# A change to a kernel

A Trainium2 kernel in raw Bass. Each change is traced through the code before it is run; then its result is given, and at the end why.

## The inputs

From the reference program:

~~~python
D_MODEL = 1024
BATCH = 1
SEQ = 256
DEPTH = 1
HEAD_DIM = 64
MIX_WIDTH = D_MODEL
A_WIDTH = D_MODEL // 4
A_HEADS = A_WIDTH // HEAD_DIM
A_DK = HEAD_DIM
A_DV = HEAD_DIM
B_WIDTH = D_MODEL // 2
B_BLOCKS = B_WIDTH // HEAD_DIM
B_CONV = 4
LRU_C = 8.0
C_WIDTH = MIX_WIDTH - A_WIDTH - B_WIDTH
C_HEADS = C_WIDTH // HEAD_DIM
C_DV = HEAD_DIM
C_DK = C_DV // 2
C_GATE_RANK = 16
C_GATE_NORM = 16.0
CHUNK = 64
D_FF = 2688
FFN_CONV = 3
EPS = 1e-6
F_FLOOR = 1e-20
IN_SIZES = (A_HEADS * A_DK, A_HEADS * A_DK, A_HEADS * A_DV, A_HEADS * A_DV,
            B_WIDTH, B_WIDTH,
            C_HEADS * C_DK, C_HEADS * C_DK, C_WIDTH, C_WIDTH, C_GATE_RANK)
IN_SPLITS = tuple(int(s) for s in np.cumsum(IN_SIZES)[:-1])
IN_COLS = int(sum(IN_SIZES))
DEPTH_2 = 2
BLK = 128
GRID_W = 64
WIN_HEADS = 4
WIN_KV_HEADS = 2
WINDOW = 128
MLA_HEADS = 4
MLA_Q_RANK = 256
MLA_KV_RANK = 128
MLA_NOPE = 64
MLA_ROPE = 32
MLA_V = 64
AX_HEADS = 4
AX_KV_HEADS = 2
DIFF_HEADS = 4
DIFF_QK = 32
def setup_inputs(seed=0):
    out = dict(first_inputs(seed))
    for name, value in second_inputs(seed + 1).items():
        if name != "x":
            out[name + "_2"] = value
    return out
def setup_inputs(seed=0):
    import zlib
    import numpy as np
    out = dict(_drawn_inputs(seed))
    spreads = {}
    factors = {'hgrn_norm': 3.765,
     'rg_b_a': 8.0,
     'rg_b_x': 4.866,
     'gla_b_gate': 4.128,
     'gla_norm': 3.719,
     'win_sink_2': 8.0,
     'mla_q_norm_2': 8.0,
     'mla_kv_norm_2': 8.0,
     'ax_q_norm_2': 8.0,
     'ax_k_norm_2': 8.0,
     'diff_subln_2': 8.0}
    for name, (base, spread) in spreads.items():
        noise = np.random.default_rng([zlib.crc32(name.encode()), seed]).standard_normal(out[name].shape)
        drawn = base * np.exp(spread * noise) if base else spread * noise
        out[name] = jnp.asarray(drawn.astype(out[name].dtype))
    for name, factor in factors.items():
        out[name] = (out[name] * factor).astype(out[name].dtype)
    return out
~~~

## The kernel

This version passes the check below. Parts that the changes do not touch are left out, as marked.

~~~python
from contextlib import ExitStack
import numpy as np
import concourse.bass as bass
from concourse import mybir
from concourse.alu_op_type import AluOpType as ALU
F32 = mybir.dt.float32
BF16 = mybir.dt.bfloat16
I32 = mybir.dt.int32
F32R = mybir.dt.float32r
ACT = mybir.ActivationFunctionType
X = mybir.AxisListType.X
P = 128
S = 256
M = S // P
D = 1024
KD = D // P
HALF = 512
HD = 64
# ... lines 19 to 35 left out
MLA_Q, MLA_KV, MLA_KR = 512, 768, 896
AX_Q, AX_V = 928, 1312
DF_Q, DF_K, DF_V = 1440, 1696, 1952
NOPE, ROPE = 64, 32
DFF2 = 2816
FT2 = DFF2 // P
EPS2 = 1e-5
ALPHA = float((2 * LAYERS) ** 0.25)
WCOLS = 256
def constants():
# ... lines 46 to 51 left out
    win = np.where(dist <= 128, -slopes[:4, None, None] * dist, np.float32(-1e30)).astype(np.float32)
    dif = (-slopes[4:, None, None] * dist).astype(np.float32)
# ... lines 54 to 60 left out
    cm, sm = angles(pos, ROPE)
# ... lines 62 to 85 left out
def program(nc, A, C, out):
    ctx = ExitStack()
    with ctx:
# ... lines 89 to 91 left out
        bank = [ctx.enter_context(nc.psum_tensor(f"bank{i}", [P, HALF], F32)) for i in range(8)]
# ... lines 93 to 96 left out
        c_pe, c_act, c_dve, c_pool = (counter(n) for n in ("pe_steps", "act_steps", "dve_steps", "pool_steps"))
# ... lines 98 to 113 left out
        def need(eng, *marks):
            best = {}
            for c, v in marks:
                best[id(c)] = (c, max(v, best.get(id(c), (c, 0))[1]))
            for c, v in best.values():
                if v > 0:
                    eng.wait_ge(c.sem, v)
        def did(eng, ins):
            return {id(pe): c_pe, id(act): c_act, id(dve): c_dve, id(pool): c_pool}[id(eng)].tick(ins)
# ... lines 123 to 140 left out
        proj = sb("proj", [P, M, IN2])
        act32 = sb("act32", [P, 2, S])
        actTh = sb("actTh", [P, 2, S], F32R)
        actTl = sb("actTl", [P, 2, S], F32R)
        nonlin = sb("nonlin", [P, 2, S])
        conv = sb("conv", [P, 2, S])
        ident = sb("ident", [P, P])
# ... lines 148 to 154 left out
        stats = sb("stats", [P, M, 2, 6])
        mv = sb("mv", [P, M, 2])
        ms = sb("ms", [P, M])
        sd = sb("sd", [P, M])
        rs = sb("rs", [P, M])
        nmr = sb("nmr", [P, M])
        gbo = sb("gbo", [P, M, D])
        big = sb("big", [P, 12900])
# ... lines 163 to 177 left out
        def bc(ap, axis, count):
            shape = list(ap.shape)
            shape.insert(axis, count)
            return ap.unsqueeze(axis).to_broadcast(shape)
        def all_partitions(ap1d, width):
            return ap1d.rearrange("(a n) -> a n", a=1).to_broadcast([P, width])
        ring_state = {"next": 0, "staged_free": [[], []], "split_free": [[], []], "dn_staged_free": [[], []], "dn_split_free": [[], []]}
# ... lines 185 to 188 left out
        def prepare(dram, width=WCOLS):
            i = ring_state["next"]
            ring_state["next"] = 1 - i
            need(sp, *ring_state["staged_free"][i])
            v = st_gu[i][:, :].rearrange("p (k n) -> p k n", k=KD)
            ld = c_gu[i].tick(sp.dma_start(v[:, :, 0:width], dram.rearrange("(k p) n -> p k n", p=P)), 16)
            hv = hi_gu[i][:, :].rearrange("p (k n) -> p k n", k=KD)
            lv = lo_gu[i][:, :].rearrange("p (k n) -> p k n", k=KD)
            need(act, ld, *ring_state["split_free"][i])
            h = c_gu_hi[i].tick(act.activation(hv[:, :, 0:width], v[:, :, 0:width], ACT.Copy))
            need(dve, h)
# ... lines 200 to 235 stand in the diff
                ps, hi, lo = bank[b][:, 0:S], xTh[:, k, :], xTl[:, k, :]
                if bias:
                    full = act32[:, k % 2, :]
                    e = (dve, act)[k % 2]
                    need(e, t, *tmp_free[k % 2])
                    if e is dve:
                        f = did(dve, dve.tensor_scalar(full, ps, gain(k), bias(k), ALU.mult, ALU.add))
                    else:
                        f = did(act, act.activation(full, ps, ACT.Identity, scale=gain(k), bias=bias(k)))
                    freed[k % 2] = [f]
                    need(act, f)
                    h = did(act, act.activation(hi, full, ACT.Copy))
                    need(dve, h, f)
                    d = did(dve, dve.tensor_tensor(lo, full, hi.bitcast(F32), ALU.subtract))
                    tmp_free[k % 2] = (d,)
                else:
                    need(act, t)
                    h = did(act, act.activation(hi, ps, ACT.Copy, scale=gain(k)) if gain else act.activation(hi, ps, ACT.Copy))
                    need(dve, h)
                    if gain:
                        d = dve.scalar_tensor_tensor(out=lo, in0=ps, scalar=gain(k), in1=hi.bitcast(F32), op0=ALU.mult, op1=ALU.subtract)
                    else:
                        d = dve.tensor_tensor(lo, ps, hi.bitcast(F32), ALU.subtract)
                    d = did(dve, d)
                    freed[k % 2] = [d]
# ... lines 261 to 288 stand in the diff
                for m in range(M):
                    k = did(pool, pool.tensor_tensor(x[:, m, :], n[:, m, :], gb[:, 0, :], ALU.mult))
                    if bias:
                        need(pool, k)
                        k = did(pool, pool.tensor_tensor(x[:, m, :], x[:, m, :], gb[:, 1, :], ALU.add))
                done = [*done, k]
            return done
        def token_chunk(prepared, out_of, ready):
            slot, split, width, hv, lv = prepared
            need(pe, split, *ready)
            for m in range(M):
                ms_ = slice(m * P, (m + 1) * P)
# ... lines 301 to 303 left out
            ring_state["split_free"][slot] = [t]
# ... lines 305 to 329 left out
        def ffn(gate_w, up_w, down_w, tiles, ready, convolved):
# ... lines 331 to 339 left out
            def split_next(it, t, which):
                if which == "gu":
                    act.wait_ge(c_gu[t].sem, at(c_gu[t], it * 32 + 32))
                    act.wait_ge(c_up.sem, at(c_up, it * 2 + t + 1))
                    act.activation(hi_gu[t][:, :], st_gu[t][:, :], ACT.Copy).then_inc(c_gu_hi[t].sem, 1)
                    dve.wait_ge(c_gu_hi[t].sem, at(c_gu_hi[t], it + 1))
                    dve.tensor_tensor(lo_gu[t][:, :], st_gu[t][:, :], hi_gu[t][:, :].bitcast(F32), ALU.subtract).then_inc(c_gu_lo[t].sem, 1)
                else:
                    act.wait_ge(c_dn[t].sem, at(c_dn[t], it * 16 + 16))
                    act.wait_ge(c_down.sem, at(c_down, it * 2 + t + 1))
                    act.activation(hi_dn[t][:, :], st_dn[t][:, :], ACT.Copy).then_inc(c_dn_hi[t].sem, 1)
                    dve.wait_ge(c_dn_hi[t].sem, at(c_dn_hi[t], it + 1))
                    dve.tensor_tensor(lo_dn[t][:, :], st_dn[t][:, :], hi_dn[t][:, :].bitcast(F32), ALU.subtract).then_inc(c_dn_lo[t].sem, 1)
            def turn(it, here, ahead):
# ... lines 354 to 360 left out
                for t in range(here):
# ... lines 362 to 369 left out
                    if convolved:
                        tap_at = (lambda tap: parc[:, tap, bass.ds(it * 2 + t, 1)])
                        act.activation(conv[:, t, :], g[:, 0:S], ACT.Identity, scale=tap_at(2), bias=tap_at(3)).then_inc(c_conv.sem, 1)
                        for tap in (1, 0):
# ... lines 374 to 376 left out
                            dve.scalar_tensor_tensor(out=cs, in0=g[:, 0:S - lag], scalar=tap_at(tap), in1=cs,
                                                     op0=ALU.mult, op1=ALU.add).then_inc(c_conv.sem, 1)
                        act.wait_ge(c_conv.sem, at(c_conv, (it * 2 + t) * 3 + 3))
                        act.activation(nonlin[:, t, :], conv[:, t, :], ACT.Gelu_apprx_tanh).then_inc(c_gelu.sem, 1)
                    else:
                        act.activation(nonlin[:, t, :], g[:, 0:S], ACT.Silu).then_inc(c_gelu.sem, 1)
                    dve.wait_ge(c_gelu.sem, at(c_gelu, it * 2 + t + 1))
                    dve.wait_ge(c_up.sem, at(c_up, it * 2 + t + 1))
                    dve.scalar_tensor_tensor(out=act32[:, t, :], in0=nonlin[:, t, :], scalar=1.0 if convolved else 0.5,
                                             in1=u[:, 0:S], op0=ALU.mult, op1=ALU.mult).then_inc(c_prod.sem, 1)
                    act.wait_ge(c_prod.sem, at(c_prod, it * 2 + t + 1))
                    act.activation(actTh[:, t, :], act32[:, t, :], ACT.Copy).then_inc(c_ahi.sem, 1)
                    dve.wait_ge(c_ahi.sem, at(c_ahi, it * 2 + t + 1))
                    dve.tensor_tensor(actTl[:, t, :], act32[:, t, :], actTh[:, t, :].bitcast(F32), ALU.subtract).then_inc(c_alo.sem, 1)
                    if t < ahead:
                        split_next(it, t, "gu")
                for t in range(here):
                    pe.wait_ge(c_alo.sem, at(c_alo, it * 2 + t + 1))
                    pe.wait_ge(c_dn_lo[t].sem, at(c_dn_lo[t], it))
                    for m in range(M):
                        for h in range(2):
                            hs = slice(h * HALF, (h + 1) * HALF)
                            ts = slice(m * P, (m + 1) * P)
                            i = mm3(bank[2 * m + h][:, :], (actTh[:, t, ts], actTl[:, t, ts]), (hi_dn[t][:, hs], lo_dn[t][:, hs]),
                                    False, False, skip_group_check=True)
# ... lines 402 to 407 stand in the diff
            if tiles % 2:
                turn(tiles // 2, 1, 0)
            for t in range(2):
                uses = (tiles + 1 - t) // 2 - 1
                for cs, per in ((c_gu, 32), (c_dn, 16), (c_gu_hi, 1), (c_dn_hi, 1), (c_gu_lo, 1), (c_dn_lo, 1)):
                    cs[t].n += per * uses
            for c, per in ((c_gate, 1), (c_up, 1), (c_down, 1), (c_gelu, 1), (c_prod, 1), (c_ahi, 1), (c_alo, 1), (c_conv, 3 if convolved else 0)):
# ... lines 415 to 418 left out
            ring_state.update(next=0, staged_free=[[(c_gu_lo[i], c_gu_lo[i].n)] for i in range(2)], split_free=[[t], [t]],
                              dn_staged_free=[[(c_dn_lo[i], c_dn_lo[i].n)] for i in range(2)], dn_split_free=[[t], [t]])
            return [t]
        def layer(l):
            at = 0
            gv = {}
            for name, width in (("mla_q_norm_2", 256), ("mla_kv_norm_2", 128), ("ax_q_norm_2", 64), ("ax_k_norm_2", 64),
                                ("diff_subln_2", 64), ("win_sink_2", 4)):
                gv[name] = gains[:, at:at + width]
                c_gain2.tick(act.dma_start(gv[name], all_partitions(A[name][l], width)), 16)
# ... lines 429 to 433 left out
            gains_in = c_gain2.tick(act.dma_start(gv["init"], all_partitions(C["lam_init"][l], 2)), 16)
# ... lines 435 to 439 left out
            ln_ok = did(dve, dve.tensor_copy(lnT[:, :, :].rearrange("p a b -> p (a b)"), bank[4][:, 0:48]))
# ... lines 441 to 457 left out
            done = norm(summed, ALPHA, EPS2, True, lambda k: lnT[:, 0, k:k + 1], lambda k: lnT[:, 3, k:k + 1], token_gain=gb_in)
            pool_done = done[-1:]
            freed = [list(done), list(done)]
            chunk_ok = []
            for ci, c0 in enumerate(starts):
# ... lines 463 to 468 left out
                k2_ = did(act, act.activation(proj[:, 1, c0:c0 + width], bank[b0 + 1][:, 0:width], ACT.Copy))
                freed[ci % 2] = [k1, k2_]
                chunk_ok += [k1, k2_]
                if ci + 2 < len(starts):
                    prepared.append(w_in_chunk(ci + 2))
            W2o = A["w_out_2"][l]
            out_ahead = [prepare(W2o[:, c * WCOLS:(c + 1) * WCOLS]) for c in range(2)]
            wuq3 = st_dn[0][:, 0:768].rearrange("p (k n) -> p k n", k=2)
            wukv2 = st_dn[1][:, 0:HALF]
            need(sp, *ring_state["dn_staged_free"][0], *ring_state["dn_staged_free"][1])
            uq_in = c_uq.tick(sp.dma_start(wuq3, A["mla_w_uq_2"][l].rearrange("(k p) n -> p k n", p=P)), 16)
            ukv_in = c_uq.tick(sp.dma_start(wukv2, A["mla_w_ukv_2"][l]), 16)
            gb_in = ln_rows(1, pool_done)
            need(dve, gains_in)
            lp = gv["lam"].rearrange("p (a b) -> p a b", a=4)
            lsum, lexp, lam = small[:, 0, 0:2], small[:, 1, 0:2], small[:, 2, 0:1]
            k = did(dve, dve.tensor_tensor(sq2[:, 0:64].rearrange("p (a b) -> p a b", a=2), lp[:, 0:4:2, :], lp[:, 1:4:2, :], ALU.mult))
            need(dve, k)
            k = did(dve, dve.tensor_reduce(lsum, sq2[:, 0:64].rearrange("p (a b) -> p a b", a=2), X, ALU.add))
            need(act, k)
            k = did(act, act.activation(lexp, lsum, ACT.Exp))
            need(dve, k)
            k = did(dve, dve.tensor_tensor(lam, lexp[:, 0:1], lexp[:, 1:2], ALU.subtract))
            need(dve, k)
# ... lines 493 to 579 stand in the diff
                if kind == "win":
                    return ([(lambda m, h=h: proj[:, m, WIN_Q + h * HD:WIN_Q + (h + 1) * HD]) for h in range(4)],
                            [(lambda m, h=h: proj[:, m, WIN_K + h * HD:WIN_K + (h + 1) * HD]) for h in range(2)], HD)
                if kind == "mla":
                    return ([(lambda m, h=h: mq[:, m, h, :]) for h in range(4)], [(lambda m, h=h: mkk[:, m, h, :]) for h in range(4)], 96)
                if kind == "ax":
                    return ([(lambda m, h=h: proj[:, m, AX_Q + h * HD:AX_Q + (h + 1) * HD]) for h in range(4)],
# ... lines 587 to 613 stand in the diff
            out_col = {"win": 0, "mla": 256, "ax": 512, "dif": 768}
            cat = proj
            v_of = {"win": (proj, WIN_V), "mla": (n, 768), "ax": (proj, AX_V), "dif": (proj, DF_V)}
            om = [gbo[:, m, :] for m in range(M)]
            st = {}
# ... lines 619 to 625 stand in the diff
                si = kinds.index(kind) % 2
                q_, k_ = sets[si]
                i2 = u % 2
                need(pe, ready_t[kind], *bank_s[i2])
                for z in range(2):
                    if kind == "dif":
                        r0, qh, kh, dim = 32 * z, pr, pr, 32
                    else:
                        r0, qh, dim = 0, 2 * pr + z, (96 if kind == "mla" else HD)
                        kh = qh if kind == "mla" else pr
                    i = pe.matmul(bank[i2][:, z * S:(z + 1) * S], q_[r0:r0 + dim, qh, m * P:(m + 1) * P], k_[r0:r0 + dim, kh, :],
                                  start=True, stop=True)
                    if kind == "dif" and z == 0:
                        need(pe, did(pe, i))
                t = did(pe, i)
                if u + 1 == len(units) or units[u + 1][0] != kind:
                    set_reads[si] = (t,)
                s3 = bank[i2][:, :].rearrange("p (a b) -> p a b", a=2)
                p3 = pb[:, i2, :].rearrange("p (a b) -> p a b", a=2)
                nm, sm, rr = small[:, 4 + i2, 0:2], small[:, 6 + i2, 0:2], small[:, 8 + i2, 0:2]
                scale = {"win": 1.0, "dif": 1.0, "ax": SCALE_C, "mla": SCALE_B}[kind]
                need(dve, t, *pb_read[i2])
                if kind in ("win", "dif"):
                    bias = win_bias[:, m, 2 * pr:2 * pr + 2, :] if kind == "win" else bc(dif_bias[:, m, pr, :], 1, 2)
                    k = did(dve, dve.scalar_tensor_tensor(out=p3, in0=s3, scalar=SCALE_A if kind == "win" else SCALE_D, in1=bias,
                                                          op0=ALU.mult, op1=ALU.add))
                    bank_s[i2] = (k,)
                    src = p3
# ... lines 654 to 656 left out
                k = did(dve, dve.tensor_reduce(nm, src, X, ALU.max, negate=True))
                need(dve, k)
                if kind == "win":
                    k = did(dve, dve.tensor_tensor(nm, nm, nsink[:, 2 * pr:2 * pr + 2], ALU.min))
# ... lines 661 to 693 stand in the diff
                t = did(pe, i)
                pb_read[i2] = (t,)
                need(act, t, *ptb_read[i2])
# ... lines 697 to 710 stand in the diff
                    for kt in range(M):
                        i = pe.matmul(bank[b][:, z * HD:(z + 1) * HD], ptb[:, i2, (2 * z + kt) * P:(2 * z + kt + 1) * P],
                                      vb[:, kt, v0 + vh * HD:v0 + (vh + 1) * HD], start=(kt == 0), stop=(kt == 1))
                t = did(pe, i)
                ptb_read[i2] = (t,)
                need(dve, t)
                if kind == "dif":
                    o0 = out_col[kind] + pr * HD
                    k = did(dve, dve.tensor_copy(om[m][:, o0:o0 + HD], bank[b][:, 0:HD]))
                else:
                    o0 = out_col[kind] + 2 * pr * HD
                    rr = small[:, 8 + i2, 0:2]
                    k = did(dve, dve.tensor_tensor(om[m][:, o0:o0 + P].rearrange("p (a b) -> p a b", a=2),
                                                   bank[b][:, 0:P].rearrange("p (a b) -> p a b", a=2), bc(rr, 2, HD), ALU.mult))
                bank_o[b] = (k,)
                return k
# ... lines 727 to 741 stand in the diff
                need(dve, (c_dve, c_dve.n))
                k = did(dve, dve.tensor_tensor(sq2[:, 0:256], d3, d3, ALU.mult))
                need(dve, k)
                k = did(dve, dve.tensor_reduce(hq[:, m, 0:4], sq2[:, 0:256].rearrange("p (h d) -> p h d", d=HD), X, ALU.add))
            need(dve, k)
            k = did(dve, dve.tensor_scalar(hq[:, :, 0:4], hq[:, :, 0:4], 1.0 / HD, EPS2, ALU.mult, ALU.add))
            need(act, k)
            k = did(act, act.activation(hq[:, :, 0:4], hq[:, :, 0:4], ACT.Sqrt))
            need(dve, k)
            k = did(dve, dve.reciprocal(hq[:, :, 0:4], hq[:, :, 0:4]))
            need(dve, k)
            k = did(dve, dve.tensor_scalar(hq[:, :, 0:4], hq[:, :, 0:4], gv["init"][:, 1:2], None, ALU.mult))
            need(dve, k)
            for m in range(M):
                d3 = om[m][:, 768:1024].rearrange("p (h d) -> p h d", d=HD)
# ... lines 757 to 763 stand in the diff
            summed = ffn(*swiglu_weights(1), FT2, done, False)
            gb_in = ln_rows(2, done[-1:])
            norm(summed, ALPHA, EPS2, True, lambda k: lnT[:, 2, k:k + 1], lambda k: lnT[:, 5, k:k + 1], token_gain=gb_in)
        def scatter_rows(dst_rows, at, dram1d, count):
            c_row.tick(pool.dma_start(dst_rows[at:at + count, :], dram1d.rearrange("(a n) -> a n", n=P)), 16)
        ident_in = c_ident.tick(sp.dma_start(ident[:, :], C["ident"]), 16)
# ... lines 770 to 772 left out
        ig = proj[:, :, 0:D]
# ... lines 774 to 784 left out
        gain_bc = proj[:, 0, 1552:2064].rearrange("p (a b) -> p a b", a=2)
# ... lines 786 to 875 left out
        def copy_by(eng, dst, scale=None):
# ... lines 877 to 1002 left out
        for lev in range(len(LEVELS) + 1):
# ... lines 1004 to 1027 left out
            for kt, qt, dst in pairs:
# ... lines 1029 to 1039 left out
                for b in range(4):
                    w = len(BANK_HEADS[b])
                    o = scoreT[dst][:, BANK_SLOT[b]:BANK_SLOT[b] + w, :]
                    p3 = bank[bs[b]][:, 0:w * P].rearrange("p (a b) -> p a b", a=w)
# ... lines 1044 to 1065 left out
        sq = dd[:, 0:512]
# ... lines 1067 to 1093 left out
        for j, dst in enumerate((0, 1, 6, 7)):
            b = 4 + j
            for m in range(M):
                i = pe.transpose(bank[b][:, m * P:(m + 1) * P], o_tok[:, m, j * P:(j + 1) * P], ident[:, :])
            t = did(pe, i)
            need(act, t)
            k = did(act, act.activation(xTh[:, dst, :], bank[b][:, 0:S], ACT.Copy))
            need(dve, k)
            k = did(dve, dve.tensor_tensor(xTl[:, dst, :], bank[b][:, 0:S], xTh[:, dst, :].bitcast(F32), ALU.subtract))
# ... lines 1103 to 1108 left out
        hT_ok = norm(summed, 1.0, EPS1, False, lambda k: col("norm_ffn", k), None)
        summed = ffn(*geglu, FT1, hT_ok, True)
        norm(summed, 1.0, EPS1, False, lambda k: col("norm_final", k), None, token_gain=g_in)
        c2 = Carve()
        win_bias, dif_bias = c2(M, 4, S), c2(M, 4, S)
# ... lines 1114 to 1127 stand in the diff
        fresh_counters()
        sp.dma_start(win_bias, C["win_bias"]).then_inc(c_par.sem, 16)
        sp.dma_start(dif_bias, C["dif_bias"]).then_inc(c_par.sem, 16)
        sp.dma_start(rope, C["rope"].rearrange("p m a b -> p m (a b)")).then_inc(c_par.sem, 16)
        sp.wait_ge(c_par.sem, 48)
# ... lines 1133 to 1140 left out
_INS = ["x", "norm_mix", "w_in", "hgrn_lower_bounds", "hgrn_norm", "rg_conv_w", "rg_conv_b", "rg_w_a", "rg_b_a", "rg_w_x",
        "rg_b_x", "rg_lambda", "gla_w_gate_up", "gla_b_gate", "gla_norm", "w_out", "norm_ffn", "ffn_w_gate", "ffn_w_val",
        "ffn_conv_w", "ffn_conv_b", "ffn_w_down", "norm_final", "w_in_2", "win_sink_2", "mla_q_norm_2", "mla_w_uq_2",
        "mla_kv_norm_2", "mla_w_ukv_2", "ax_q_norm_2", "ax_k_norm_2", "diff_lambda_2", "diff_subln_2", "w_out_2",
# ... lines 1145 to 1162 left out
~~~

## The check

Each version is built for the chip and then run in the instruction-level simulator with its race detector on. The run must end, and the outputs must be finite and agree with the reference within bounds. A version can fail by a data race, a semaphore race, a deadlock, NaN or inf, wrong values, a read of memory that it has not written, or a refusal by the build. The simulator fills memory that was never written with NaN and refuses most reads of bytes that still belong to an earlier tile. The race detector takes semaphore waits and drains, with what follows from them, as order. Queue order serves between TensorE's matmuls and transposes, except in the row-tile case below; on another engine it does not order a compute instruction's write after an earlier compute instruction's read, whatever the distance. It also counts as data races, when nothing orders them, two engines on one PSUM bank and 32-partition quadrant, reads included; two matmuls from different row tiles of one tiling mode into one bank and quadrant; and two Pool instructions in which different Q7 cores both read or both write the same 16 partitions, the cores being counted from each operand's start partition. A wait on an engine's compute instruction covers its earlier compute instructions. Most reads of SBUF or PSUM bytes last written under another tensor's name are refused, padding included.

## Change 1, to the kernel above

~~~diff
--- before.py
+++ after.py
@@ -200,36 +200,13 @@
             lo = c_gu_lo[i].tick(dve.tensor_tensor(lv[:, :, 0:width], v[:, :, 0:width], hv[:, :, 0:width].bitcast(F32), ALU.subtract))
             ring_state["staged_free"][i] = [lo]
             return i, lo, width, hv, lv
-        def stats_and_rstd(m, eps, centred, y_done):
-            need(dve, *y_done)
-            for h in range(2):
-                k = did(dve, dve.bn_stats(stats[:, m, h, :], x[:, m, h * HALF:(h + 1) * HALF]))
-            need(dve, k)
-            k = did(dve, dve.bn_aggr(mv[:, m, :], stats[:, m, :, :].rearrange("p a b -> p (a b)")))
-            need(dve, k)
-            if centred:
-                k = did(dve, dve.tensor_scalar(ms[:, m:m + 1], mv[:, m, 1:2], eps, None, ALU.add))
-            else:
-                k = did(dve, dve.scalar_tensor_tensor(out=ms[:, m:m + 1], in0=mv[:, m, 0:1], scalar=mv[:, m, 0:1],
-                                                      in1=mv[:, m, 1:2], op0=ALU.mult, op1=ALU.add))
-                need(dve, k)
-                k = did(dve, dve.tensor_scalar(ms[:, m:m + 1], ms[:, m:m + 1], eps, None, ALU.add))
-            need(act, k)
-            k = did(act, act.activation(sd[:, m:m + 1], ms[:, m:m + 1], ACT.Sqrt))
-            need(dve, k)
-            k = did(dve, dve.reciprocal(rs[:, m:m + 1], sd[:, m:m + 1]))
-            if centred:
-                need(dve, k)
-                k = did(dve, dve.scalar_tensor_tensor(out=nmr[:, m:m + 1], in0=mv[:, m, 0:1], scalar=-1.0,
-                                                      in1=rs[:, m:m + 1], op0=ALU.mult, op1=ALU.mult))
-            return k
         def transpose_tiles(src, gain, bias, src_done, extra=()):
             done = []
             freed = [list(extra), list(extra)]
             tmp_free = [(), ()]
             for k in range(KD):
                 b = 6 + k % 2
-                need(pe, *freed[k % 2], *src_done)
+                need(pe, *freed[k % 2], *(src_done if len(src_done) < 4 else src_done[2 * (k // 4):2 * (k // 4) + 2]))
                 for m in range(M):
                     t = pe.transpose(bank[b][:, m * P:(m + 1) * P], src[:, m, k * P:(k + 1) * P], ident[:, :])
                 t = did(pe, t)
@@ -261,28 +238,53 @@
                 done.append(d)
             return [done[-1], h]
         def norm(added, alpha, eps, centred, gain, bias, token_gain=None):
-            nd = []
+            act.preload_act_table(ACT.Sqrt)
+            if added:
+                need(dve, *added)
+            yd = []
             for m in range(M):
-                yd = []
                 if added:
-                    need(dve, *added)
                     for h in range(2):
                         xs = x[:, m, h * HALF:(h + 1) * HALF]
                         yd.append(did(dve, dve.scalar_tensor_tensor(out=xs, in0=xs, scalar=alpha, in1=bank[2 * m + h][:, :],
                                                                     op0=ALU.mult, op1=ALU.add)))
-                k = stats_and_rstd(m, eps, centred, yd)
-                e = (act, dve)[m]
-                need(e, k)
-                if e is dve:
-                    if centred:
-                        i = dve.tensor_scalar(n[:, m, :], x[:, m, :], rs[:, m:m + 1], nmr[:, m:m + 1], ALU.mult, ALU.add)
+                for h in range(2):
+                    need(dve, *yd[2 * m + h:2 * m + h + 1])
+                    k = did(dve, dve.bn_stats(stats[:, m, h, :], x[:, m, h * HALF:(h + 1) * HALF]))
+            for m in range(M):
+                need(dve, k)
+                did(dve, dve.bn_aggr(mv[:, m, :], stats[:, m, :, :].rearrange("p a b -> p (a b)")))
+            k = (c_dve, c_dve.n)
+            need(dve, k)
+            if centred:
+                k = did(dve, dve.tensor_scalar(ms[:, :], mv[:, :, 1], eps, None, ALU.add))
+            else:
+                k = did(dve, dve.tensor_tensor(ms[:, :], mv[:, :, 0], mv[:, :, 0], ALU.mult))
+                need(dve, k)
+                k = did(dve, dve.scalar_tensor_tensor(out=ms[:, :], in0=ms[:, :], scalar=eps, in1=mv[:, :, 1], op0=ALU.add, op1=ALU.add))
+            need(act, k)
+            k = did(act, act.activation(sd[:, :], ms[:, :], ACT.Sqrt))
+            need(dve, k)
+            k = did(dve, dve.reciprocal(rs[:, :], sd[:, :]))
+            if centred:
+                need(dve, k)
+                k = did(dve, dve.scalar_tensor_tensor(out=nmr[:, :], in0=mv[:, :, 0], scalar=-1.0, in1=rs[:, :], op0=ALU.mult, op1=ALU.mult))
+            need(act, k)
+            need(dve, k)
+            nd = []
+            for q in range(2):
+                qs_ = slice(q * HALF, (q + 1) * HALF)
+                for m, e in enumerate((act, dve)):
+                    if e is dve:
+                        if centred:
+                            i = dve.tensor_scalar(n[:, m, qs_], x[:, m, qs_], rs[:, m:m + 1], nmr[:, m:m + 1], ALU.mult, ALU.add)
+                        else:
+                            i = dve.tensor_scalar(n[:, m, qs_], x[:, m, qs_], rs[:, m:m + 1], None, ALU.mult)
+                    elif centred:
+                        i = act.activation(n[:, m, qs_], x[:, m, qs_], ACT.Identity, scale=rs[:, m:m + 1], bias=nmr[:, m:m + 1])
                     else:
-                        i = dve.tensor_scalar(n[:, m, :], x[:, m, :], rs[:, m:m + 1], None, ALU.mult)
-                elif centred:
-                    i = act.activation(n[:, m, :], x[:, m, :], ACT.Identity, scale=rs[:, m:m + 1], bias=nmr[:, m:m + 1])
-                else:
-                    i = act.activation(n[:, m, :], x[:, m, :], ACT.Copy, scale=rs[:, m:m + 1])
-                nd.append(did(e, i))
+                        i = act.activation(n[:, m, qs_], x[:, m, qs_], ACT.Copy, scale=rs[:, m:m + 1])
+                    nd.append(did(e, i))
             done = transpose_tiles(n, gain, bias, nd)
             if token_gain:
                 need(pool, token_gain, *nd, *done)
@@ -402,6 +404,7 @@
                     i.then_inc(c_down.sem, 1)
                 for t in range(ahead):
                     split_next(it, t, "dn")
+            act.preload_act_table(ACT.Gelu_apprx_tanh if convolved else ACT.Silu)
             with nc.Fori(0, tiles // 2 - 1) as it:
                 turn(it, 2, 2)
             turn(tiles // 2 - 1, 2, tiles % 2)
@@ -493,87 +496,96 @@
             lam_ok = did(dve, dve.tensor_tensor(lam, lam, gv["init"][:, 0:1], ALU.add))
             nsink = small[:, 3, 0:4]
             sink_ok = did(dve, dve.tensor_scalar(nsink, gv["win_sink_2"], -1.0, None, ALU.mult))
-            need(act, *chunk_ok, gains_in)
-            need(dve, *chunk_ok)
-            for m in range(M):
-                did(act, act.activation(cn[:, m, 0:256], proj[:, m, MLA_Q:MLA_Q + 256], ACT.Square, accum_out=hq[:, m, 0:1]))
-                k = did(act, act.activation(cn[:, m, 256:384], proj[:, m, MLA_KV:MLA_KV + 128], ACT.Square, accum_out=hq[:, m, 1:2]))
-                need(dve, k)
-                need(dve, (c_dve, c_dve.n))
-                k = did(dve, dve.tensor_tensor(sq2, proj[:, m, AX_Q:AX_Q + 384], proj[:, m, AX_Q:AX_Q + 384], ALU.mult))
-                need(dve, k)
-                k = did(dve, dve.tensor_reduce(hq[:, m, 2:8], sq2.rearrange("p (h d) -> p h d", d=HD), X, ALU.add))
-            need(dve, k)
-            hr = hq[:, :, 8:16]
-            did(dve, dve.tensor_scalar(hr[:, :, 0:1], hq[:, :, 0:1], 1.0 / 256, EPS2, ALU.mult, ALU.add))
-            did(dve, dve.tensor_scalar(hr[:, :, 1:2], hq[:, :, 1:2], 1.0 / 128, EPS2, ALU.mult, ALU.add))
-            k = did(dve, dve.tensor_scalar(hr[:, :, 2:8], hq[:, :, 2:8], 1.0 / HD, EPS2, ALU.mult, ALU.add))
-            need(act, k)
-            k = did(act, act.activation(hr, hr, ACT.Sqrt))
-            need(dve, k)
-            k = did(dve, dve.reciprocal(hr, hr))
-            need(dve, k)
-            for m in range(M):
-                did(dve, dve.scalar_tensor_tensor(out=cn[:, m, 0:256], in0=proj[:, m, MLA_Q:MLA_Q + 256], scalar=hr[:, m, 0:1],
-                                                  in1=gv["mla_q_norm_2"], op0=ALU.mult, op1=ALU.mult))
-                cn_ok = did(dve, dve.scalar_tensor_tensor(out=cn[:, m, 256:384], in0=proj[:, m, MLA_KV:MLA_KV + 128],
-                                                          scalar=hr[:, m, 1:2], in1=gv["mla_kv_norm_2"], op0=ALU.mult, op1=ALU.mult))
-            for m in range(M):
-                axh = proj[:, m, AX_Q:AX_Q + 384].rearrange("p (h d) -> p h d", d=HD)
-                k = did(dve, dve.tensor_tensor(axh, axh, bc(hr[:, m, 2:8], 2, HD), ALU.mult))
-                need(dve, k)
-                did(dve, dve.tensor_tensor(axh[:, 0:4], axh[:, 0:4], bc(gv["ax_q_norm_2"], 1, 4), ALU.mult))
-                k = did(dve, dve.tensor_tensor(axh[:, 4:6], axh[:, 4:6], bc(gv["ax_k_norm_2"], 1, 2), ALU.mult))
-            tf = {6: (), 7: ()}
-            for j in range(3):
-                b = 6 + j % 2
-                need(pe, cn_ok, *tf[b])
-                for m in range(M):
-                    i = pe.transpose(bank[b][:, m * P:(m + 1) * P], cn[:, m, j * P:(j + 1) * P], ident[:, :])
-                t = did(pe, i)
-                need(act, t)
-                ct_ok = did(act, act.activation(cT[:, j, :], bank[b][:, 0:S], ACT.Copy))
-                tf[b] = (ct_ok,)
-            need(pe, ct_ok, uq_in, ukv_in, *freed[0], *freed[1])
-            for m in range(M):
-                for k_ in range(2):
-                    pe.matmul(bank[m][:, 0:384], cT[:, k_, m * P:(m + 1) * P], wuq3[:, k_, :], start=(k_ == 0), stop=(k_ == 1))
-                i = pe.matmul(bank[2 + m][:, :], cT[:, 2, m * P:(m + 1) * P], wukv2, start=True, stop=True)
-            t = did(pe, i)
-            ring_state["dn_staged_free"] = [[t], [t]]
             mq = n[:, :, 0:384].rearrange("p m (h d) -> p m h d", d=96)
             mkk = n[:, :, 384:768].rearrange("p m (h d) -> p m h d", d=96)
             mv_ = n[:, :, 768:1024].rearrange("p m (h d) -> p m h d", d=HD)
-            need(act, t, *done)
-            need(dve, t, *done)
-            for m in range(M):
-                k = did(act, act.activation(n[:, m, 0:384], bank[m][:, 0:384], ACT.Copy))
-                kv4 = bank[2 + m][:, :].rearrange("p (h d) -> p h d", d=128)
+            hr = hq[:, :, 8:16]
+            mark = {}
+            tr_free = {6: tuple(done), 7: tuple(done)}
+            def sums_of_squares():
+                need(act, *chunk_ok, gains_in)
+                for m in range(M):
+                    did(act, act.activation(cn[m][:, 0:256], proj[:, m, MLA_Q:MLA_Q + 256], ACT.Square, accum_out=hq[:, m, 0:1]))
+                    k = did(act, act.activation(cn[m][:, 256:384], proj[:, m, MLA_KV:MLA_KV + 128], ACT.Square, accum_out=hq[:, m, 1:2]))
+                mark["sq"] = k
+                for m in range(M):
+                    need(dve, (c_dve, c_dve.n))
+                    k = did(dve, dve.tensor_tensor(sq2, proj[:, m, AX_Q:AX_Q + 384], proj[:, m, AX_Q:AX_Q + 384], ALU.mult))
+                    need(dve, k)
+                    k = did(dve, dve.tensor_reduce(hq[:, m, 2:8], sq2.rearrange("p (h d) -> p h d", d=HD), X, ALU.add))
+            def rstd():
+                need(dve, mark["sq"], (c_dve, c_dve.n))
+                did(dve, dve.tensor_scalar(hr[:, :, 0:1], hq[:, :, 0:1], 1.0 / 256, EPS2, ALU.mult, ALU.add))
+                did(dve, dve.tensor_scalar(hr[:, :, 1:2], hq[:, :, 1:2], 1.0 / 128, EPS2, ALU.mult, ALU.add))
+                k = did(dve, dve.tensor_scalar(hr[:, :, 2:8], hq[:, :, 2:8], 1.0 / HD, EPS2, ALU.mult, ALU.add))
+                need(act, k)
+                mark["sd"] = did(act, act.activation(hr, hr, ACT.Sqrt))
+            def latents():
+                need(dve, mark["sd"])
+                k = did(dve, dve.reciprocal(hr, hr))
+                need(dve, k)
+                for m in range(M):
+                    did(dve, dve.scalar_tensor_tensor(out=cn[m][:, 0:256], in0=proj[:, m, MLA_Q:MLA_Q + 256], scalar=hr[:, m, 0:1],
+                                                      in1=gv["mla_q_norm_2"], op0=ALU.mult, op1=ALU.mult))
+                    mark["cn"] = did(dve, dve.scalar_tensor_tensor(out=cn[m][:, 256:384], in0=proj[:, m, MLA_KV:MLA_KV + 128],
+                                                                   scalar=hr[:, m, 1:2], in1=gv["mla_kv_norm_2"], op0=ALU.mult, op1=ALU.mult))
+            def axial_gains():
+                need(pool, *chunk_ok, mark["cn"])
+                for m in range(M):
+                    axh = proj[:, m, AX_Q:AX_Q + 384].rearrange("p (h d) -> p h d", d=HD)
+                    k = did(pool, pool.tensor_tensor(axh, axh, bc(hr[:, m, 2:8], 2, HD), ALU.mult))
+                    need(pool, k)
+                    did(pool, pool.tensor_tensor(axh[:, 0:4], axh[:, 0:4], bc(gv["ax_q_norm_2"], 1, 4), ALU.mult))
+                    did(pool, pool.tensor_tensor(axh[:, 4:6], axh[:, 4:6], bc(gv["ax_k_norm_2"], 1, 2), ALU.mult))
+            def latents_T():
+                for j in range(3):
+                    b = 6 + j % 2
+                    need(pe, mark["cn"], *tr_free[b])
+                    for m in range(M):
+                        i = pe.transpose(bank[b][:, m * P:(m + 1) * P], cn[m][:, j * P:(j + 1) * P], ident[:, :])
+                    t = did(pe, i)
+                    need(act, t)
+                    mark["cT"] = did(act, act.activation(cT[:, j, :], bank[b][:, 0:S], ACT.Copy))
+                    tr_free[b] = (mark["cT"],)
+            def up_projections(m):
+                need(pe, mark["cT"], uq_in, ukv_in, *tr_free[6], *tr_free[7])
+                for k_ in range(2):
+                    pe.matmul(bank[6][:, 0:384], cT[:, k_, m * P:(m + 1) * P], wuq3[:, k_, :], start=(k_ == 0), stop=(k_ == 1))
+                t = did(pe, pe.matmul(bank[7][:, :], cT[:, 2, m * P:(m + 1) * P], wukv2, start=True, stop=True))
+                ring_state["dn_staged_free"] = [[t], [t]]
+                need(act, t, *done)
+                k = did(act, act.activation(n[:, m, 0:384], bank[6][:, 0:384], ACT.Copy))
+                tr_free[6] = (k,)
+                kv4 = bank[7][:, :].rearrange("p (h d) -> p h d", d=128)
                 did(act, act.activation(mkk[:, m, :, 0:NOPE], kv4[:, :, 0:NOPE], ACT.Copy))
-                mla_copied = did(act, act.activation(mv_[:, m, :, :], kv4[:, :, NOPE:128], ACT.Copy))
-            need(dve, mla_copied)
-            def rotate(m, a, b_, cosv, sinv, heads, tmp):
-                t1, t2 = tmp[:, m, 0, 0:16 * heads].rearrange("p (h d) -> p h d", d=16), tmp[:, m, 1, 0:16 * heads].rearrange("p (h d) -> p h d", d=16)
+                k = did(act, act.activation(mv_[:, m, :, :], kv4[:, :, NOPE:128], ACT.Copy))
+                tr_free[7] = (k,)
+                mark["up"] = k
+            def rotate(m, a, b_, cosv, sinv, heads):
+                t1, t2 = (rt[:, m, z, 0:16 * heads].rearrange("p (h d) -> p h d", d=16) for z in range(2))
                 cv, sv = bc(cosv, 1, heads), bc(sinv, 1, heads)
-                need(dve, (c_dve, c_dve.n))
-                did(dve, dve.tensor_tensor(t1, a, sv, ALU.mult))
-                k = did(dve, dve.tensor_tensor(t2, b_, sv, ALU.mult))
-                need(dve, k)
-                did(dve, dve.tensor_tensor(a, a, cv, ALU.mult))
-                k = did(dve, dve.tensor_tensor(b_, b_, cv, ALU.mult))
-                need(dve, k)
-                did(dve, dve.tensor_tensor(a, a, t2, ALU.subtract))
-                return did(dve, dve.tensor_tensor(b_, b_, t1, ALU.add))
-            for m in range(M):
+                need(pool, (c_pool, c_pool.n))
+                did(pool, pool.tensor_tensor(t1, a, sv, ALU.mult))
+                k = did(pool, pool.tensor_tensor(t2, b_, sv, ALU.mult))
+                need(pool, k)
+                did(pool, pool.tensor_tensor(a, a, cv, ALU.mult))
+                k = did(pool, pool.tensor_tensor(b_, b_, cv, ALU.mult))
+                need(pool, k)
+                did(pool, pool.tensor_tensor(a, a, t2, ALU.subtract))
+                return did(pool, pool.tensor_tensor(b_, b_, t1, ALU.add))
+            def rotations(m):
                 rp = rope[:, m, :].rearrange("p (a b) -> p a b", a=6)
-                rotate(m, mq[:, m, :, 64:80], mq[:, m, :, 80:96], rp[:, 0, :], rp[:, 1, :], 4, rt)
-                kr = proj[:, m, MLA_KR:MLA_KR + 32].rearrange("p (a b) -> p a b", a=2)
-                k = rotate(m, kr[:, 0:1, :], kr[:, 1:2, :], rp[:, 0, :], rp[:, 1, :], 1, rt)
-                need(dve, k)
-                mla_ok = did(dve, dve.tensor_copy(mkk[:, m, :, 64:96], bc(proj[:, m, MLA_KR:MLA_KR + 32], 1, 4)))
                 axh = proj[:, m, AX_Q:AX_Q + 384].rearrange("p (h d) -> p h d", d=HD)
                 for hf in range(2):
-                    ax_ok = rotate(m, axh[:, :, 32 * hf:32 * hf + 16], axh[:, :, 32 * hf + 16:32 * hf + 32], rp[:, 2 + hf, :], rp[:, 4 + hf, :], 6, rt)
+                    mark["ax"] = rotate(m, axh[:, :, 32 * hf:32 * hf + 16], axh[:, :, 32 * hf + 16:32 * hf + 32],
+                                        rp[:, 2 + hf, :], rp[:, 4 + hf, :], 6)
+                kr = proj[:, m, MLA_KR:MLA_KR + 32].rearrange("p (a b) -> p a b", a=2)
+                k = rotate(m, kr[:, 0:1, :], kr[:, 1:2, :], rp[:, 0, :], rp[:, 1, :], 1)
+                need(pool, k, mark["up"])
+                did(pool, pool.tensor_copy(mkk[:, m, :, 64:96], bc(proj[:, m, MLA_KR:MLA_KR + 32], 1, 4)))
+                mark["mla"] = rotate(m, mq[:, m, :, 64:80], mq[:, m, :, 80:96], rp[:, 0, :], rp[:, 1, :], 4)
+            pieces = [sums_of_squares, rstd, latents, axial_gains, latents_T, lambda: up_projections(0), lambda: up_projections(1),
+                      lambda: rotations(0), lambda: rotations(1)]
             sets = [(qT, kT), (qT2, kT2)]
             proj_h = {}
             def views(kind):
@@ -587,27 +599,26 @@
                             [(lambda m, h=h: proj[:, m, AX_Q + 256 + h * HD:AX_Q + 256 + (h + 1) * HD]) for h in range(2)], HD)
                 return ([(lambda m, h=h: proj[:, m, DF_Q + h * HD:DF_Q + (h + 1) * HD]) for h in range(4)],
                         [(lambda m, h=h: proj[:, m, DF_K + h * HD:DF_K + (h + 1) * HD]) for h in range(4)], HD)
-            ready_of = {"win": [*chunk_ok], "mla": [mla_ok, mla_copied], "ax": [ax_ok], "dif": [*chunk_ok]}
             kinds = ["win", "dif", "ax", "mla"]
-            tr_state = {"free": {6: tf[6], 7: tf[7]}, "n": 0}
+            tr_n = [0]
             set_reads = [(), ()]
             def transposes(kind):
                 si = kinds.index(kind) % 2
                 q_, k_ = sets[si]
                 qv, kv, dim = views(kind)
-                need(pe, *ready_of[kind])
+                need(pe, *(chunk_ok if kind in ("win", "dif") else [mark["ax"]] if kind == "ax" else [mark["mla"], mark["up"]]))
                 for dst, vs in ((q_, qv), (k_, kv)):
                     for p0 in range(0, len(vs), 2):
-                        b = 6 + tr_state["n"] % 2
-                        tr_state["n"] += 1
-                        need(pe, *tr_state["free"][b])
+                        b = 6 + tr_n[0] % 2
+                        tr_n[0] += 1
+                        need(pe, *tr_free[b])
                         for z in range(2):
                             for m in range(M):
                                 i = pe.transpose(bank[b][0:dim, (2 * z + m) * P:(2 * z + m + 1) * P], vs[p0 + z](m), ident[:, :])
                         t = did(pe, i)
                         need(act, t, *set_reads[si])
                         e = did(act, act.activation(dst[0:dim, p0:p0 + 2, :], bank[b][0:dim, :].rearrange("p (a b) -> p a b", a=2), ACT.Copy))
-                        tr_state["free"][b] = (e,)
+                        tr_free[b] = (e,)
                 ready_t[kind] = e
             ready_t = {}
             units = [(kind, m, pr) for kind in kinds for pr in range(4 if kind == "dif" else 2) for m in range(M)]
@@ -619,7 +630,7 @@
             bank_s, bank_t, bank_o = {0: (), 1: ()}, {2: (), 3: ()}, {4: (), 5: ()}
             for d_ in (bank_s, bank_t, bank_o):
                 for b in d_:
-                    d_[b] = (mla_copied, ln_ok)
+                    d_[b] = (*freed[0], *freed[1], ln_ok)
             pb_read, ptb_read = [(), ()], [(), ()]
             def stage0(u):
                 kind, m, pr = units[u]
@@ -661,33 +672,37 @@
                 elif scale != 1.0:
                     k = did(dve, dve.tensor_scalar(nm, nm, scale, None, ALU.mult))
                 need(act, k, *pb_read[i2])
+                if kind == "win":
+                    ex = small[:, 10 + i2, 0:2]
+                    for z in range(2):
+                        did(act, act.activation(ex[:, z:z + 1], nm[:, z:z + 1], ACT.Exp, bias=gv["win_sink_2"][:, 2 * pr + z:2 * pr + z + 1]))
                 for z in range(2):
                     k = did(act, act.activation(p3[:, z, :], src[:, z, :], ACT.Exp, scale=scale, bias=nm[:, z:z + 1], accum_out=sm[:, z:z + 1]))
                 if kind in ("ax", "mla"):
                     bank_s[i2] = (k,)
+                st[u] = k
+            def stage1(u):
+                kind, m, pr = units[u]
+                i2 = u % 2
+                maps = 1 if kind == "dif" else 2
+                b = 2 + i2
+                p3 = pb[:, i2, :].rearrange("p (a b) -> p a b", a=2)
+                sm, rr = small[:, 6 + i2, 0:2], small[:, 8 + i2, 0:2]
+                k = st[u]
+                need(dve, k, *bank_o[4 + i2])
                 if kind == "win":
-                    ex = small[:, 10 + i2, 0:2]
-                    for z in range(2):
-                        k = did(act, act.activation(ex[:, z:z + 1], nm[:, z:z + 1], ACT.Exp, bias=gv["win_sink_2"][:, 2 * pr + z:2 * pr + z + 1]))
-                    need(dve, k)
-                    k = did(dve, dve.tensor_tensor(sm, sm, ex, ALU.add))
-                need(dve, k)
-                k = did(dve, dve.reciprocal(rr, sm))
+                    k2_ = did(dve, dve.tensor_tensor(sm, sm, small[:, 10 + i2, 0:2], ALU.add))
+                    need(dve, k2_)
+                k2_ = did(dve, dve.reciprocal(rr, sm))
                 if kind == "dif":
-                    need(dve, k)
+                    need(dve, k2_)
                     k = did(dve, dve.tensor_scalar(rr[:, 1:2], rr[:, 1:2], lam, None, ALU.mult))
                     need(dve, k)
                     k = did(dve, dve.tensor_scalar(p3[:, 1, :], p3[:, 1, :], rr[:, 1:2], None, ALU.mult))
                     need(dve, k)
                     k = did(dve, dve.scalar_tensor_tensor(out=p3[:, 0, :], in0=p3[:, 0, :], scalar=rr[:, 0:1], in1=p3[:, 1, :],
                                                           op0=ALU.mult, op1=ALU.subtract))
-                st[u] = k
-            def stage1(u):
-                kind, m, pr = units[u]
-                i2 = u % 2
-                maps = 1 if kind == "dif" else 2
-                b = 2 + i2
-                need(pe, st[u], *bank_t[b])
+                need(pe, k, *bank_t[b])
                 for z in range(maps):
                     for kt in range(M):
                         i = pe.transpose(bank[b][:, (2 * z + kt) * P:(2 * z + kt + 1) * P], pb[:, i2, z * S + kt * P:z * S + (kt + 1) * P], ident[:, :])
@@ -697,14 +712,13 @@
                 w = 2 * maps * P
                 k = did(act, act.activation(ptb[:, i2, 0:w], bank[b][:, 0:w], ACT.Copy))
                 bank_t[b] = (k,)
-                st[u] = (st[u], k)
+                st[u] = k
             def stage2(u):
                 kind, m, pr = units[u]
                 i2 = u % 2
                 maps = 1 if kind == "dif" else 2
                 b = 4 + i2
-                sdone, k = st[u]
-                need(pe, k, *bank_o[b])
+                need(pe, st[u], *bank_o[b])
                 vb, v0 = v_of[kind]
                 for z in range(maps):
                     vh = {"win": pr, "ax": pr, "mla": 2 * pr + z, "dif": pr}[kind]
@@ -727,15 +741,19 @@
             need(dve, lam_ok, sink_ok)
             need(act, sink_ok)
             transposes("win")
-            for u in range(len(units) + 1):
-                if 1 <= u:
+            for u in range(len(units) + 2):
+                if u < len(units):
+                    stage0(u)
+                    if u + 3 < len(units) and units[u + 3][0] not in ready_t:
+                        while pieces and units[u + 3][0] in ("ax", "mla"):
+                            pieces.pop(0)()
+                        transposes(units[u + 3][0])
+                if 1 <= u <= len(units):
                     stage1(u - 1)
-                if u < len(units):
-                    if u + 1 < len(units) and units[u + 1][0] not in ready_t:
-                        transposes(units[u + 1][0])
-                    stage0(u)
-                if 1 <= u:
-                    o_ok = stage2(u - 1)
+                if 2 <= u:
+                    o_ok = stage2(u - 2)
+                if pieces:
+                    pieces.pop(0)()
             need(dve, o_ok)
             for m in range(M):
                 d3 = om[m][:, 768:1024]
@@ -757,7 +775,7 @@
                 k = did(dve, dve.tensor_tensor(d3, d3, bc(hq[:, m, 0:4], 2, HD), ALU.mult))
                 need(dve, k)
                 k = did(dve, dve.tensor_tensor(d3, d3, bc(gv["diff_subln_2"], 1, 4), ALU.mult))
-            ct = transpose_tiles(gbo, None, None, [k], extra=(*tr_state["free"][6], *tr_state["free"][7]))
+            ct = transpose_tiles(gbo, None, None, [k], extra=(*tr_free[6], *tr_free[7]))
             summed = out_product(W2o, out_ahead, [*ct, *[z for d_ in (bank_s, bank_t) for v in d_.values() for z in v]])
             ffn_ahead(*swiglu_weights(1))
             done = norm(summed, ALPHA, EPS2, True, lambda k: lnT[:, 1, k:k + 1], lambda k: lnT[:, 4, k:k + 1], token_gain=gb_in)
@@ -1114,14 +1132,13 @@
         rope = c2(M, 6 * 16)
         qT, kT = c2(4, S), c2(4, S)
         qT2, kT2 = c2(4, S), c2(4, S)
-        flat = gbo[:, :, :].rearrange("p a b -> p (a b)")
-        cn = flat[:, 0:768].rearrange("p (a b) -> p a b", a=M)
-        cT = flat[:, 768:1536].rearrange("p (a b) -> p a b", a=3)
+        cT = c2(3, S)
         pb = c2(2, 512)
         ptb = c2(2, 512)
         small = c2(16, 8)
         sq2 = c2(384)
-        rt = flat[:, 1536:1920].rearrange("p (a b c) -> p a b c", a=M, b=2)
+        cn = [t_[:, :, :].rearrange("p a b -> p (a b)")[:, 0:384] for t_ in (conv, nonlin)]
+        rt = act32[:, :, :].rearrange("p a b -> p (a b)")[:, 0:384].rearrange("p (a b c) -> p a b c", a=M, b=2)
         gains = c2(256 + 128 + 64 + 64 + 64 + 4 + 128 + 2)
         hq = c2(M, 16)
         SCALE_A, SCALE_B, SCALE_C, SCALE_D = HD ** -0.5, (NOPE + ROPE) ** -0.5, HD ** -0.5, 32 ** -0.5
~~~

### Trace

1. Inventory, in diff order.
 - `stats_and_rstd` is removed. `transpose_tiles` takes half of `src_done` when it has four marks.
 - `norm` is rewritten: the statistics of both m are batched, `ms/sd/rs/nmr` are [P,2], `n` is written in column halves, and the Sqrt table is preloaded.
 - `ffn` preloads Gelu or Silu.
 - The latent and axial work becomes nine `pieces`. Rotations and axial gains move to `pool`; the up-projections move to banks 6 and 7.
 - `transposes` uses `tr_free`. Banks 0 to 5 start from `freed` and `ln_ok`.
 - In `stage0` the sink exps come first. The sum, reciprocal and dif combination move to `stage1`. The loop has three stages over 22 trips.
 - `cn` is in conv/nonlin, `rt` in act32, `cT` in big.

2. `norm`. Is each read behind a wait? `need(dve, *added)` comes first, and each `bn_stats` waits for its own `yd[2*m+h]`. `bn_aggr` waits for the last `bn_stats`, which covers all four. `k = (c_dve, c_dve.n)` covers both aggregates. Uncentred: ms = mean², then (ms + eps) + var, the same value. `sd`, `rs` and `nmr` each sit behind a wait, and `need(act, k)` and `need(dve, k)` precede the writes of `n`.

3. Halves. `nd` = [act q0, dve q0, act q1, dve q1]. k=0 and k=3 read columns 0:512 and wait for nd[0:2]; k=4 and k=7 wait for nd[2:4]. The `gbo` call passes one mark and takes the old path. Pool writes `x` only after `*nd`. Correct.

4. Space. In floats: 2048+2048+192+4096+768+1024+1024+128+384+710+32 = 12454, below 12900. `cn[m]` uses 384 of 512; `rt` uses 2·2·96 = 384 of 512, and six heads need 96. Every carved name is written before it is read: `cn` by Square, `cT` by the copy, `rt` by the first products.

5. Units: win 0–3, dif 4–11, ax 12–15, mla 16–19. Pieces run at the ends of trips 0 to 8. `transposes("dif")` comes at u=1, "ax" at u=9 and "mla" at u=13, so all marks exist. Set 0 is rewritten at u=9 behind `set_reads[0]` from u=3; set 1 at u=13 behind the mark from u=11.

6. `need(dve, *chunk_ok)` is gone. Can DVE read `proj` too early in `sums_of_squares`? PE waited for `chunk_ok` in `transposes("win")`, and `stage0(0)` made DVE wait on a later PE matmul. Covered transitively.

7. Pool. The first write of `axh` waits for `chunk_ok` and `mark["cn"]`, a DVE mark later than DVE's reads of AX and after the `gains_in` wait. Each `rotate` starts with `need(pool, (c_pool, c_pool.n))` and waits between its pairs. `mq` and `mkk` wait for `mark["up"]`, by then the m=1 mark. All operands are in SBUF from partition 0, so Pool is legal and the cores keep to their own partitions. The rope barrier lines are left out; Pool also follows DVE here.

8. Banks 6 and 7: `up_projections` waits for both `tr_free`, ACT copies, then the marks are renewed. 384 and 512 columns fit a bank. Banks 0 to 5 start behind the projection copies; the first transpose into 6 and 7 waits for `done`.

9. Buffers by parity. `stage0(u)` rewrites pb behind `pb_read` from `stage1(u-2)`, issued one trip before. `stage1(u)` rewrites ptb behind `stage2(u-2)`. `rr` is overwritten behind `*bank_o[4 + i2]`, the product of u-2. ACT's writes of `sm` and `ex` follow a DVE mark later than their reads. The write-after-read side holds.

10. The read-after-write side of `rr`. Formerly `st[u]` for win, ax and mla was the reciprocal's mark, and PE waited on it, so DVE's `need(dve, t)` in `stage2` followed from it. Now the reciprocal is `k2_`, while `need(pe, k, *bank_t[b])` uses `k = st[u]`, ACT's last Exp. For mla nobody waits on `k2_` directly. Is it covered by something else?

11. Middle trip, unit 14: reciprocal in trip 15. Trip 16 runs `stage0(16)`, where DVE waits on its own reduce, later than the reciprocal. Then comes product 14. Covered.

12. Unit 18: reciprocal in trip 19, then product 17. In trip 20 `stage1(19)` waits for `bank_o[5]`, product 17, a DVE mark after reciprocal 18. Covered.

13. Unit 19: reciprocal in trip 20, into small[:, 9, 0:2]. Then product 18 waits only for PE. In trip 21 there is no `stage0` and no `stage1`, and pieces are empty. `stage2(19)`: PE waits for `st[19]`, an ACT copy which waited for PE and `ptb_read`, and for `bank_o[5]`, product 17, older than reciprocal 19. DVE then waits for PE's t and reads `rr`. No path leads from reciprocal 19 to that read. Only DVE queue order, with one product between, stands there.

14. Does that serve? The detector takes waits and drains as order and grants queue order to TensorE. The Trainium skill's VectorE page says that DRAIN does not make a same-engine read-after-write safe, though it measured that one intervening DVE op removed the stale read. So the value would likely be right, while the detector has no ordering edge.

15. Deadlock: each added wait names an instruction issued earlier in one global order, so no cycle. Whether the builder accepts `preload_act_table` is not shown.

16. Weighing: values, space and the other waits close. The one open place is met on every schedule at the last mla unit: VectorE's reciprocal writes `rr`, and its product reads it with no wait between. The forecast is a data race; the doubt is whether the detector tolerates a same-engine read after write with one instruction between.

Verdict before the run: it fails with a data race (chance of passing: 38 in 100).

### Result

The version failed with a data race.

~~~text
RaceCondition: Single-core race (core 0)
READ(big) without proper synchronization with prior op WRITE(big) which is DVE instruction #635, but this READ is only synchronized with DVE instructions through #634.
Prior Instruction I-4944 : DVE Reciprocal wait:S[dve_steps]>=163 out=[dt.float32@big_set+11272:[[12900, 128], [1, 2]]] in=[dt.float32@big_set+11256:[[12900, 128], [1, 2]]]  update:S[dve_steps]++1
Current Instruction I-4967 : DVE TensorTensor wait:S[pe_steps]>=106 out=[dt.float32@gbo_set+1408:[[2048, 128], [1, 128]]] in=[dt.float32@bank5_set:[[512, 128], [1, 128]], dt.float32@big_set+11272:[[12900, 128], [1, 2], [0, 64]]] op=AluOpType.mult  update:S[dve_steps]++1
~~~

## Trying a fix

Step 13 found it. #635, I-4944, is unit 19's reciprocal into small[:, 9, 0:2] (offset 11200 + 72 = 11272). I-4967 is its mla product, from bank5 into gbo+1408. It waits only for PE, and its order reaches DVE #634. The product needs the mark `k2_`.

~~~diff
--- before.py
+++ after.py
@@ -713,5 +713,5 @@
                 k = did(act, act.activation(ptb[:, i2, 0:w], bank[b][:, 0:w], ACT.Copy))
                 bank_t[b] = (k,)
-                st[u] = k
+                st[u] = (k, k2_)
             def stage2(u):
                 kind, m, pr = units[u]
@@ -719,5 +719,5 @@
                 maps = 1 if kind == "dif" else 2
                 b = 4 + i2
-                need(pe, st[u], *bank_o[b])
+                need(pe, st[u][0], *bank_o[b])
                 vb, v0 = v_of[kind]
                 for z in range(maps):
@@ -728,5 +728,5 @@
                 t = did(pe, i)
                 ptb_read[i2] = (t,)
-                need(dve, t)
+                need(dve, t, st[u][1])
                 if kind == "dif":
                     o0 = out_col[kind] + pr * HD
~~~

Each product now waits for its own unit's reciprocal as well as for PE, so unit 19 gains the missing edge while PE still starts its transposes without that mark. The mark is always issued one trip earlier, so no cycle arises, and no space changes. The remaining risk is a second race hidden later, in the tail, the batched `norm` or the next layer; the printed waits there appear complete. Chance of passing: 81 in 100.

The patched version passed the check.

The run confirms the missing wait and shows no second fault behind it; the patched version was not run on a chip. The patch cures the fault with a true completion wait on the reciprocal. The change's staging stays, and PE still starts its transposes for win, ax and mla without that mark. The dif copy, which does not read `rr`, takes the wait too, though PE's mark already covers it.

## Why change 1 failed

The deciding rule comes from the check and the message: waits and drains make order, and VectorE's queue order did not serve for this read after a write with one instruction between.

Before the change, `st[u] = k` held the reciprocal's mark for win, ax and mla, and `need(pe, st[u], *bank_t[b])` carried it through PE to the product.

On a chip, the Trainium skill's VectorE page reports stale same-engine reads without a semaphore, but also that one intervening DVE op removed them. Unit 18's product stands between here, so likely only the checker objects (chip behaviour not run).

The trace in hindsight. Step 13 decided it, with steps 11 and 12 showing why earlier units are covered.

The failing run settles the doubt in steps 14 and 16: the detector does not tolerate this same-engine read after write with one instruction between. It also settles the builder question of step 15, since that version, with its `preload_act_table` lines, was built and reached the simulator. The patched version then ran to the end. The rope barrier lines of step 7 were left out, and that part rested on transitive order.

To carry over. When a software pipeline is re-staged and a producer's mark no longer travels in the variable that the next engine waits on, check each read of its result, those on the producer's own engine included, above all in the last trips, where the earlier stages that supplied newer waits no longer run.
